# A change to a kernel

A Trainium2 kernel in Tile for eight cores. Each change is traced through the code before it is run; then its result is given, and at the end why.

## The inputs

From the reference program:

~~~python
D_MODEL = 1024
BATCH = 1
SEQ = 256
DEPTH = 2
CONV_DIM = D_MODEL // 2
CONV_WIDTH = 31
POOL_WINDOWS = (2, 4, 8, 16)
N_POOL_GROUPS = len(POOL_WINDOWS)
POOL_DIM = D_MODEL // 2
POOL_GROUP_DIM = POOL_DIM // N_POOL_GROUPS
POOL_GROUP_OUT = D_MODEL // N_POOL_GROUPS
IN_SPLITS = (CONV_DIM, 2 * CONV_DIM, 2 * CONV_DIM + POOL_DIM, 2 * CONV_DIM + POOL_DIM + D_MODEL)
IN_COLS = 2 * CONV_DIM + POOL_DIM + 2 * D_MODEL
D_FF = 2816
N_EXPERTS = 8
TOP_K = 2
D_FF_EXPERT = 3584
RMS_EPS = 1e-6
LN_EPS = 1e-5
kernel_name = "hybrid_conv_pool_gated_moe_trunk"
_drawn_inputs = setup_float32
def setup_float32(seed: int = 0) -> dict:
    key = jax.random.key(0)
    ks = iter(jax.random.split(key, 32))
    n_dense = (DEPTH + 1) // 2
    n_moe = DEPTH // 2
    f32 = jnp.float32
    def nrm(shape, scale):
        return jax.random.normal(next(ks), shape, f32) * scale
    def gain(shape):
        return 1.0 + 0.02 * jax.random.normal(next(ks), shape, f32)
    return {
        "x": nrm((BATCH, SEQ, D_MODEL), 1.0),
        "mix_norm": gain((DEPTH, D_MODEL)),
        "w_in": nrm((DEPTH, D_MODEL, IN_COLS), D_MODEL ** -0.5),
        "conv_dw": nrm((DEPTH, CONV_WIDTH, CONV_DIM), CONV_WIDTH ** -0.5),
        "conv_dw_b": nrm((DEPTH, CONV_DIM), 0.02),
        "conv_ln_g": gain((DEPTH, CONV_DIM)),
        "conv_ln_b": nrm((DEPTH, CONV_DIM), 0.02),
        "w_conv_out": nrm((DEPTH, CONV_DIM, D_MODEL), CONV_DIM ** -0.5),
        "w_pool": nrm((DEPTH, N_POOL_GROUPS, POOL_GROUP_DIM, POOL_GROUP_OUT), POOL_GROUP_DIM ** -0.5),
        "pool_scale": gain((DEPTH, D_MODEL)),
        "w_out": nrm((DEPTH, D_MODEL, D_MODEL), D_MODEL ** -0.5),
        "ffn_norm": gain((DEPTH, D_MODEL)),
        "dense_w_gate": nrm((n_dense, D_MODEL, D_FF), D_MODEL ** -0.5),
        "dense_w_up": nrm((n_dense, D_MODEL, D_FF), D_MODEL ** -0.5),
        "dense_w_down": nrm((n_dense, D_FF, D_MODEL), D_FF ** -0.5),
        "router_w": nrm((n_moe, D_MODEL, N_EXPERTS), D_MODEL ** -0.5),
        "moe_w_gate": nrm((n_moe, N_EXPERTS, D_MODEL, D_FF_EXPERT), D_MODEL ** -0.5),
        "moe_w_up": nrm((n_moe, N_EXPERTS, D_MODEL, D_FF_EXPERT), D_MODEL ** -0.5),
        "moe_w_down": nrm((n_moe, N_EXPERTS, D_FF_EXPERT, D_MODEL), D_FF_EXPERT ** -0.5),
        "final_norm": gain((D_MODEL,)),
    }
def setup_float32(seed=0):
    import zlib
    import numpy as np
    out = dict(_drawn_inputs(seed))
    spreads = {}
    factors = {}
    for name, (base, spread) in spreads.items():
        noise = np.random.default_rng([zlib.crc32(name.encode()), seed]).standard_normal(out[name].shape)
        drawn = base * np.exp(spread * noise) if base else spread * noise
        out[name] = __import__('jax').numpy.asarray(drawn.astype(out[name].dtype))
    for name, factor in factors.items():
        out[name] = (out[name] * factor).astype(out[name].dtype)
    return out
def setup_inputs():
    return {k: jnp.asarray(v).astype(jnp.bfloat16) for k, v in setup_float32(0).items()}
~~~

## The kernel

This version passes the check below. Parts that the changes do not touch are left out, as marked.

~~~python
import numpy as np
import ml_dtypes
from concourse import bass, mybir
BF = mybir.dt.bfloat16
F32 = mybir.dt.float32
I32 = mybir.dt.int32
AF = mybir.ActivationFunctionType
ALU = mybir.AluOpType
AX = mybir.AxisListType
T = 256
D = 1024
C = 96
FF = 3584
NFT = FF // 128
EIGHT = ("core_a", "core_b", "hbm")
GROUPS = [list(range(8))]
WINDOWS = (2, 4, 8, 16)
def input_shard_spec():
    return {
        "conv_dw": (None, None, EIGHT),
        "conv_dw_b": (None, EIGHT),
        "conv_ln_g": (None, EIGHT),
        "conv_ln_b": (None, EIGHT),
        "w_conv_out": (None, None, EIGHT),
        "w_pool": (None, ("core_a", "core_b"), None, "hbm"),
        "pool_scale": (None, EIGHT),
        "w_out": (None, None, EIGHT),
        "dense_w_gate": (None, None, EIGHT),
        "dense_w_up": (None, None, EIGHT),
        "dense_w_down": (None, None, EIGHT),
# ... lines 31 to 35 left out
CB = {}
CB_N = 0
def _tables():
# ... lines 39 to 62 left out
    t = np.arange(256)
    pcb = np.zeros((8, 128, 384), np.float32)
    pcf = np.zeros((8, 128, 16), np.float32)
    for c in range(8):
        w = WINDOWS[c // 2]
        d = t[None, :] - t[:, None]
        band = ((d >= 0) & (d < w)) / np.minimum(t + 1, w)[None, :] - (d == 0)
        pcb[c, :, 0:256] = band[0:128, :]
        pcb[c, :, 256:384] = band[128:, 128:]
        pcf[c, :, c] = 1.0
        pcf[c, :, 8:8 + c] = 1.0
    return cb, boff, cf, foff, pcb.astype(ml_dtypes.bfloat16), pcf
def kernel(tc, ins, outs):
    nc = tc.nc
# ... lines 77 to 83 left out
    V, A, PE, G = nc.vector, nc.scalar, nc.tensor, nc.gpsimd
# ... lines 85 to 88 left out
    const = es.enter_context(tc.sbuf_pool(name="const", bufs=1))
    late = es.enter_context(tc.sbuf_pool(name="late", bufs=1))
    work = es.enter_context(tc.sbuf_pool(name="work", bufs=2))
    ps = es.enter_context(tc.psum_pool(name="ps", bufs=6))
    psa = es.enter_context(tc.psum_pool(name="psa", bufs=2))
    gu = es.enter_context(tc.sbuf_pool(name="gu", bufs=1))
    def pst(name="pt"):
        return ps.tile([128, 512], F32, name=name, tag="ps")
    def psb(name="pb"):
        return ps.tile([128, 1024], BF, name=name, tag="ps")
    cb = const.tile([128, cb_np.shape[1]], BF, name="cb")
    cf = const.tile([128, cf_np.shape[1]], F32, name="cf")
    pcb = const.tile([128, 384], BF, name="pcb")
    pcf = const.tile([128, 16], F32, name="pcf")
    def B(n):
        o, w = boff[n]
        return cb[:, o:o + w]
    def Fc(n):
        o, w = foff[n]
        return cf[:, o:o + w]
# ... lines 109 to 111 left out
    early = early_cm.__enter__()
    def rsqrt(y, x, a):
        V.tensor_scalar(y.bitcast(I32), x.bitcast(I32), -0.5, float(0x5F375A86), ALU.mult, ALU.add)
        V.tensor_tensor(a, x, y, ALU.mult)
        V.tensor_tensor(a, a, y, ALU.mult)
        V.scalar_tensor_tensor(x, a, -10.0 / 3.0, a, ALU.add, ALU.mult)
        V.tensor_scalar(x, x, 0.375, 1.875, ALU.mult, ALU.add)
        V.tensor_tensor(y, y, x, ALU.mult)
    xt = early.tile([128, 3, D], BF, name="xt", tag="xt_wdd")
    for i in range(2):
        ld.dma_start(out=xt[:, i, :], in_=ins["x"][0, i * 128:(i + 1) * 128, :])
    A.dma_start(out=cb[:, 0:128], in_=cb_d[:, 0:128])
    xo = early.tile([128, 2, 128], BF, name="xo")
    rows = const.tile([16, 128], BF, name="rows")
    rowb = const.tile([24, 128], BF, name="rowb")
    dwr = const.tile([62, 128], BF, name="dwr")
    COL_MIX0, COL_MIX1, COL_FFN0, COL_FFN1 = 0, 8, 16, 24
    def dup(ap):
        return ap.unsqueeze(1).broadcast_to((ap.shape[0], 2, 64))
    A.dma_start(out=rows[:], in_=ins["mix_norm"][:, :].rearrange("l (k p) -> (l k) p", p=128))
    A.dma_start(out=dwr[:].rearrange("r (h c) -> r h c", h=2), in_=dup(ins["conv_dw"][:, :, :].rearrange("l k c -> (l k) c")))
    G.dma_start(out=rowb[0:16, :], in_=ins["ffn_norm"][:, :].rearrange("l (k p) -> (l k) p", p=128))
    G.dma_start(out=rowb[16:18, :], in_=ins["pool_scale"][:, :])
    for r, nm in ((18, "conv_dw_b"), (20, "conv_ln_g"), (22, "conv_ln_b")):
        G.dma_start(out=rowb[r:r + 2, :].rearrange("r (h c) -> r h c", h=2), in_=dup(ins[nm][:, :]))
    rw_b = const.tile([128, 8], BF, name="rw_b")
    G.dma_start(out=rw_b[:], in_=ins["router_w"][0, :, :])
    vf = const.tile([128, 40], F32, name="vf")
    dwf = const.tile([128, 62], F32, name="dwf")
    wi = ins["w_in"]
    def load_win1(pool):
        w = pool.tile([128, 8, 512], BF, name="win1", tag="win")
        wl = wi[1].rearrange("(k p) c -> p k c", p=128)
        for kk in (0, 4):
            k4 = slice(kk, kk + 4)
            q(w[:, k4, 0:64], wl[:, k4, bass.ds(pid * 64, 64)], 128)
            q(w[:, k4, 64:128], wl[:, k4, bass.ds(pid * 64 + 512, 64)], 128)
            q(w[:, k4, 128:256], wl[:, k4, bass.ds((pid // 2) * 128 + 1024, 128)], 256)
            q(w[:, k4, 256:384], wl[:, k4, bass.ds(pid * 128 + 1536, 128)], 256)
            q(w[:, k4, 384:512], wl[:, k4, bass.ds(pid * 128 + 2560, 128)], 256)
        return w
    def load_win(l, pool):
        w = pool.tile([128, 8, 512], BF, name=f"win{l}", tag="win")
        wl = wi[l].rearrange("(k p) c -> p k c", p=128)
        ld.dma_start(out=w[:, :, 0:64], in_=wl[:, :, bass.ds(pid * 64, 64)])
        ld.dma_start(out=w[:, :, 64:128], in_=wl[:, :, bass.ds(pid * 64 + 512, 64)])
        ld.dma_start(out=w[:, :, 128:256], in_=wl[:, :, bass.ds((pid // 2) * 128 + 1024, 128)])
        ld.dma_start(out=w[:, :, 256:384], in_=wl[:, :, bass.ds(pid * 128 + 1536, 128)])
        ld.dma_start(out=w[:, :, 384:512], in_=wl[:, :, bass.ds(pid * 128 + 2560, 128)])
        return w
    def load_rest(l, pool):
        wp = pool.tile([128, 128], BF, name=f"wp{l}")
        q(wp[:], ins["w_pool"][l, 0, :, :], 64)
        wc = pool.tile([64, 8, 128], BF, name=f"wc{l}")
        q(wc[:], ins["w_conv_out"][l].rearrange("(r p) c -> p r c", p=64), 256)
        wo = pool.tile([128, 8, 128], BF, name=f"wo{l}")
        q(wo[:], ins["w_out"][l].rearrange("(p k) c -> p k c", k=8), 256)
        return wp, wc, wo
    win = [load_win(0, early), None]
    queue = []
    def q(dst, src, kb):
        queue.append((dst, src, kb))
    def burst(inst, kb):
        first = inst
        while queue and kb > 0:
            d, sr, n = queue.pop(0)
            i = ld.dma_start(out=d, in_=sr)
            kb -= n
            if first is not None:
                tc.add_manual_dep(i.ins, first.ins.name, mybir.DependencyInfo(
                    mybir.DependencyClass.Sync, mybir.DependencyReason.DATA), reason="paced weight stream")
                first = None
# ... lines 184 to 189 left out
    wdg = early.tile([128, 8, 352], BF, name="wdg")
    for kk in range(0, 8, 2):
        q(wdg[:, kk:kk + 2, :], ins["dense_w_gate"][0].rearrange("(k p) c -> p k c", p=128)[:, kk:kk + 2, :], 176)
    STt = late.tile([128, 8, 4], F32, name="st")
    ST = [STt, STt]
    Yt = late.tile([64, 8, 2, 128], BF, name="y")
    Y = [Yt, Yt]
    Mt = late.tile([128, 8, T], BF, name="m")
    M = [Mt, Mt]
    Lp = Mt
    Xa = late.tile([128, 8, T], BF, name="x")
    Xb = Xa
    SSa = late.tile([128, 8, 2], F32, name="ss")
    SSb = SSa
    XT = Xa[:].rearrange("p r (i f) -> p r i f", i=2)
    ARt = gu.tile([128, 16, T], BF, name="ar", tag="moe_w_up6")
    AR = [Lp[:], ARt[:, 0:8, :], ARt[0:96, 8:16, :]]
    LG = late.tile([128, 8, 18], F32, name="lg")
    cc_cm = tc.collective(replica_groups=GROUPS, sems=15,
                          shared_outs=[t[:] for t in (STt, Yt, Mt, Xa, SSa, LG, ARt)])
    cc = cc_cm.__enter__()
    sem_i = [0]
    def bcast(dst, src, pat, kind="repeat", **kw):
        s = cc.sems[sem_i[0]]
        sem_i[0] += 1
        inc = cc.remote_dma_broadcast_einops(dst, src, remote_sem=s, **{kind: pat}, **kw)
        cc.wait_inc(s, inc, acquire=[dst])
    wsrc = const.tile([128, 256], BF, name="wsrc")
    V.memset(wsrc[:], 1.0)
    pwarm = psa.tile([128, 512], F32, name="pwarm", tag="psa")
    def warm(n):
        for _ in range(n):
            PE.matmul(pwarm[:, 0:256], wsrc[:, 0:128], wsrc[:], start=True, stop=True)
    warm(14)
    pv = psb("pv")
# ... lines 225 to 229 left out
    hT = early.tile([128, 8, T], BF, name="hT", tag="hT")
    ss0 = work.tile([128, 2], F32, name="ss0", bufs=1)
    hx_t = early.tile([128, 8, 352], BF, name="hx", tag="hx_wdu")
    hx = hx_t[:].rearrange("p k f -> p (k f)")[:, 0:D]
    for i in range(2):
        A.activation(hx, xt[:, i, :], AF.Square, accum_out=ss0[:, i:i + 1])
    for k in range(8):
        pt = psb()
        for i in range(2):
            PE.transpose(pt[:, i * 128:(i + 1) * 128], xt[:, i, k * 128:(k + 1) * 128], B("ident"))
        V.tensor_scalar(hT[:, k, :], pt[:, 0:T], vf[:, k:k + 1], None, ALU.mult)
    wdu = early.tile([128, 8, 352], BF, name="wdu", tag="hx_wdu")
    for kk in range(0, 8, 2):
        q(wdu[:, kk:kk + 2, :], ins["dense_w_up"][0].rearrange("(k p) c -> p k c", p=128)[:, kk:kk + 2, :], 176)
    wdd_t = early.tile([128, 3, D], BF, name="wdd", tag="xt_wdd")
    wdd = wdd_t[:].rearrange("p a b -> p (a b)")
# ... lines 246 to 253 left out
    gfin = const.tile([128, 256], BF, name="gfin")
# ... lines 255 to 258 left out
    def queue_gu(j):
        for nm, lst in (("moe_w_gate", wg_t), ("moe_w_up", wu_t)):
            t = gu.tile([128, 8, 512], BF, name=f"{nm}{j}", tag=f"{nm}{j}")
            src = ins[nm][0, 0].rearrange("(k p) c -> p k c", p=128)
            for kk in range(8):
                q(t[:, kk, :], src[:, kk, j * 512:(j + 1) * 512], 128)
            lst.append(t)
    for j in range(6):
        queue_gu(j)
    xres = const.tile([128, T], F32, name="xres0", tag="xres", bufs=2)
    gown = const.tile([128, 3], F32, name="gown")
    gtmp = const.tile([128, 8], F32, name="gtmp")
    g_mix1, g_ffn0, g_ffn1 = gown[:, 0:1], gown[:, 1:2], gown[:, 2:3]
    def prep_b():
        pv = psb("pv")
        PE.transpose(pv[:, 0:24], rowb[:], B("ident")[0:24, 0:24])
        V.tensor_copy(vf[:, 16:40], pv[:, 0:24])
    def prep_c():
        pt = psb("pxo")
        for i in range(2):
            PE.transpose(pt[:, i * 128:(i + 1) * 128], xo[:, i, :], B("ident"))
        V.tensor_copy(xres[:], pt[:, 0:T])
        for n, c0 in ((0, COL_MIX1), (1, COL_FFN0), (2, COL_FFN1)):
            V.tensor_tensor(gtmp[:], vf[:, c0:c0 + 8], pcf[:, 0:8], ALU.mult)
            V.tensor_reduce(gown[:, n:n + 1], gtmp[:], AX.X, ALU.add)
    dgs = {}
    def diag(l, ks, eng):
        if l not in dgs:
            dgs[l] = late.tile([128, 31, 128], BF, name="diag", tag="diag")
        for k in ks:
            s1 = dwf[:, l * 31 + k:l * 31 + k + 1]
            if eng is A:
                A.activation(dgs[l][:, k, :], B("ident"), AF.Copy, scale=s1)
            else:
                eng.tensor_scalar(dgs[l][:, k, :], B("ident"), s1, None, ALU.mult)
    o375 = const.tile([128, 128], F32, name="o375")
    G.memset(o375[:], 1.0)
    u2 = late.tile([128, 286], BF, name="u2", tag="u2")
    V.memset(u2[0:64, 0:30], 0.0)
    burst(None, 1150)
    def get_rstd(SS, fill=()):
        rr = work.tile([128, 8], F32, name="rr")
        if SS is None:
            ss = ss0[:]
        else:
            V.tensor_reduce(rr[:, 0:2], SS[:].rearrange("p r f -> p f r"), AX.X, ALU.add)
            ss = rr[:, 0:2]
        V.tensor_scalar(rr[:, 2:4], ss, 1.0 / D, 1e-6, ALU.mult, ALU.add)
        rt = work.tile([128, 2], F32, name="rt")
        rsqrt(rt[:], rr[:, 2:4], rr[:, 4:6])
        dr = work.tile([128, 2, 128], F32, name="dr", tag="f", bufs=4)
        pr = pst("pr")
        for i in range(2):
            V.tensor_scalar(dr[:, i, :], B("ident"), rt[:, i:i + 1], None, ALU.mult)
            PE.matmul(pr[:, i * 128:(i + 1) * 128], o375[:], dr[:, i, :], start=True, stop=True)
        rbc = work.tile([128, T], F32, name="rbc", bufs=1)
        A.activation(rbc[:], pr[:, 0:T], AF.Copy)
        return rbc, rt
    def mixer(l, X, SS):
        w = win[l]
        wp, wc, wo = rest[l]
        pab = pst("pab")
        for k in range(8):
            PE.matmul(pab[:, 0:T], w[:, k, 0:128], X[:, k, :], start=k == 0, stop=k == 7)
        if l == 0:
            diag(0, range(22, 31), G)
            diag(0, range(13, 22), A)
            diag(0, range(0, 6), V)
        rbc_t, rtok = get_rstd(SS)
        rbc = rbc_t[:]
        if l == 0:
            diag(0, range(6, 13), V)
        src = work.tile([128, T], F32, name="sab", tag="f", bufs=4)
        V.tensor_tensor(src[:], pab[:, 0:T], rbc, ALU.mult)
        th = work.tile([64, T], F32, name="th", tag="f", bufs=4)
        A.activation(th[:], src[64:128, 0:T], AF.Tanh, scale=0.5)
        V.scalar_tensor_tensor(u2[0:64, 30:286], th[:], 1.0, src[0:64, 0:T], ALU.add, ALU.mult)
        A.activation(u2[64:128, 0:158], u2[0:64, 128:286], AF.Copy)
        if l == 0:
            prep_b()
        dwb = vf[:, 34 + l:35 + l]
        def p_proj():
            pp = pst("pp")
            for i in range(2):
                for k in range(8):
                    PE.matmul(pp[:, i * 128:(i + 1) * 128], X[:, k, i * 128:(i + 1) * 128], w[:, k, 128:256],
                              start=k == 0, stop=k == 7)
            return pp
        def gates():
            pg = pst("pg")
            for q in range(2):
                for k in range(8):
                    PE.matmul(pg[:, q * T:(q + 1) * T], w[:, k, 256 + 128 * q:384 + 128 * q], X[:, k, :],
                              start=k == 0, stop=k == 7)
            return pg
        pp = p_proj()
        pg = gates() if l else None
        pk = work.tile([128, 2, 128], BF, name="pk", tag="h", bufs=6)
        sg = work.tile([128, 512], F32, name="sg", bufs=1)
        def gate_scale():
            for q in range(2):
                V.tensor_tensor(sg[:, q * T:(q + 1) * T], pg[:, q * T:(q + 1) * T], rbc, ALU.mult)
            A.activation(sg[:], sg[:], AF.Tanh, scale=0.5)
        pc = pst("pc")
        for k in range(31):
            PE.matmul(pc[:, 0:128], dgs[l][:, k, :], u2[:, k:k + 128], start=k == 0, stop=k == 30)
        for i in range(2):
            A.activation(pk[:, i, :], pp[:, i * 128:(i + 1) * 128], AF.Copy, scale=rtok[:, i:i + 1])
        if l:
            gate_scale()
        v16 = work.tile([128, 128], BF, name="v16", bufs=1)
        A.activation(v16[:], pc[:, 0:128], AF.Identity, bias=dwb)
        sq = work.tile([128, 128], BF, name="vsq", bufs=1)
        V.tensor_tensor(sq[:], v16[:], v16[:], ALU.mult)
        p2 = pst("p2")
        PE.matmul(p2[:, 0:2], v16[:], B("hsel"), start=True, stop=True)
        PE.matmul(p2[:, 2:4], sq[:], B("hsel"), start=True, stop=True)
        sts = work.tile([128, 4], F32, name="sts")
        ev = V.tensor_copy(sts[:], p2[:, 0:4])
        bcast(ST[l][:], sts[:], "R p f -> S p R f")
        burst(ev, (1000, 1100)[l])
        pvt = psa.tile([128, 1024], BF, name="pvt", tag="psa")
        PE.transpose(pvt[:, 0:128], v16[:], B("ident"))
        if l == 0:
            pg = gates()
        else:
            warm(18)
        pd = pst("pd")
        PE.matmul(pd[:, 0:256], pk[:, 0, :], pcb[:, 0:256], start=True, stop=False)
        PE.matmul(pd[:, 128:256], pk[:, 1, :], pcb[:, 256:384], start=False, stop=True)
        dts = work.tile([128, T], BF, name="dts", tag="h", bufs=6)
        A.activation(dts[:], pd[:, 0:T], AF.Copy)
        py = pst("py")
        PE.matmul(py[:, 0:T], wp[:], dts[:], start=True, stop=True)
        S4 = work.tile([128, 16], F32, name="S4", bufs=1)
        V.tensor_reduce(S4[:, 0:4], ST[l][:].rearrange("p r f -> p f r"), AX.X, ALU.add)
        mu, va, rs, sa = S4[:, 0:2], S4[:, 4:6], S4[:, 6:8], S4[:, 8:10]
        V.scalar_tensor_tensor(va, mu, -1.0, mu, ALU.mult, ALU.mult)
        V.tensor_tensor(va, S4[:, 2:4], va, ALU.add)
        V.tensor_scalar(va, va, 0.0, 1e-5, ALU.max, ALU.add)
        rsqrt(rs, va, sa)
        zt = work.tile([128, 128], BF, name="zt", bufs=1)
        for h in range(2):
            V.tensor_scalar(zt[:, 64 * h:64 * h + 64], pvt[:, 64 * h:64 * h + 64], S4[:, h:h + 1], S4[:, 6 + h:7 + h],
                            ALU.subtract, ALU.mult)
        pz = psb("pz")
        PE.transpose(pz[:, 0:128], zt[:], B("ident"))
        ys = work.tile([128, 128], BF, name="ys", bufs=1)
        ev = A.activation(ys[:], pz[:, 0:128], AF.Silu, scale=vf[:, 36 + l:37 + l], bias=vf[:, 38 + l:39 + l])
        bcast(Y[l][:], ys[:], "R (h c) t -> S c R h t", sizes=dict(h=2))
        burst(ev, (850, 850)[l])
        warm(18)
        if l == 0:
            gate_scale()
        V.tensor_scalar(sg[:], sg[:], 0.5, 0.5, ALU.mult, ALU.add)
        if l == 0:
            prep_c()
        tp = work.tile([128, T], F32, name="tp", bufs=1)
        V.scalar_tensor_tensor(tp[:], py[:, 0:T], vf[:, 32 + l:33 + l], sg[:, T:2 * T], ALU.mult, ALU.mult)
        pyc = pst("pyc")
        for r in range(8):
            PE.matmul(pyc[:, 0:T], wc[:, r, :], Y[l][:, r, :, :], start=r == 0, stop=r == 7)
        m1 = work.tile([128, T], F32, name="m1", tag="f", bufs=4)
        V.tensor_tensor(m1[:], pyc[:, 0:T], sg[:, 0:T], ALU.mult)
        ms = work.tile([128, T], BF, name="ms", tag="h", bufs=6)
        ev = V.tensor_tensor(ms[:], m1[:], tp[:], ALU.add)
        bcast(M[l][:], ms[:], "R (a k) t -> S (R a) k t", sizes=dict(k=8))
        burst(ev, (800, 800)[l])
        warm(18)
        if l == 0:
            diag(1, range(0, 12), V)
        px = pst("px")
        for r in range(8):
            PE.matmul(px[:, 0:T], wo[:, r, :], M[l][:, r, :], start=r == 0, stop=r == 7)
        return px
    def send_x(delta, xold, g, X, SS, nm, kb):
        xrg = work.tile([128, T], F32, name="xrg", tag="f", bufs=4)
        V.tensor_scalar(xrg[:], xold[:], g, None, ALU.mult)
        xg = work.tile([128, T], BF, name="xg", tag="h", bufs=6)
        V.scalar_tensor_tensor(xg[:], delta, g, xrg[:], ALU.mult, ALU.add)
        bcast(X[:], xg[:], "R p f -> S p R f")
        xnew = const.tile([128, T], F32, name=nm, tag="xres", bufs=2)
        V.tensor_tensor(xnew[:], delta, xold[:], ALU.add)
        sq = work.tile([128, T], BF, name="sq", tag="h", bufs=6)
        A.activation(sq[:], xnew[:], AF.Square)
        p1 = pst("p1")
        for i in range(2):
            PE.matmul(p1[:, i:i + 1], sq[:, i * 128:(i + 1) * 128], B("ones")[:, 0:1], start=True, stop=True)
        s1 = work.tile([128, 2], F32, name="s1")
        ev = V.tensor_copy(s1[:], p1[:, 0:2])
        bcast(SS[:], s1[:], "R p f -> S p R f")
        burst(ev, kb)
        warm(16)
        return xnew
    px = mixer(0, hT, None)
    xres1 = send_x(px[:, 0:T], xres, g_ffn0, Xa, SSa, "xres1", 4300)
    act = early.tile([128, 3, T], BF, name="act")
    pgu = []
    def wcol(w, k, m):
        return w[:, k, 0:256].rearrange("p (c s) -> p s c", s=2)[:, m, :] if m < 2 else w[:, k, 256:352]
    for m in range(3):
        n = 128 if m < 2 else 96
        pgt = pst("pgt")
        pgu.append(pgt)
        for i, w in enumerate((wdg, wdu)):
            for k in range(8):
                PE.matmul(pgt[0:n, i * T:(i + 1) * T], wcol(w, k, m), Xa[:, k, :], start=k == 0, stop=k == 7)
        if m == 0:
            rbc, _ = get_rstd(SSa)
    for m in range(3):
        n = 128 if m < 2 else 96
        gt = work.tile([128, 2, T], BF, name="gt", tag="f", bufs=4)
        V.tensor_tensor(gt[0:n], pgu[m][0:n].rearrange("p (i t) -> p i t", i=2),
                        rbc[0:n].unsqueeze(1).broadcast_to((n, 2, T)), ALU.mult)
        sl = work.tile([128, T], BF, name="sl", tag="h", bufs=6)
        A.activation(sl[0:n], gt[0:n, 0, :], AF.Silu)
        ev = V.tensor_tensor(act[0:n, m, :], sl[0:n], gt[0:n, 1, :], ALU.mult)
        bcast(AR[m], act[0:n, m, :], "R p f -> S p R f")
    burst(ev, 800)
    diag(1, range(12, 31), V)
    warm(6)
    pl = pst("pl")
    for m in range(3):
        for r in range(8):
            n = 128 if m < 2 else 96
            PE.matmul(pl[:, 0:T], wdd01[:, r, m, :] if m < 2 else wdd2[0:96, r, :], AR[m][:, r, :],
                      start=m + r == 0, stop=m + r == 9)
    xres2 = send_x(pl[:, 0:T], xres1, g_mix1, Xb, SSb, "xres2", 3200)
    xres2g = const.tile([128, T], F32, name="xres2g")
    G.tensor_scalar(xres2g[:], xres2[:], g_ffn1, None, ALU.mult)
    early_cm.__exit__(None, None, None)
    queue_gu(6)
    dn = es.enter_context(tc.sbuf_pool(name="dn", bufs=1, reuse_waits="tile"))
    wd_t = [None] * 7
    src = ins["moe_w_down"][0, 0].rearrange("(k p) c -> p k c", p=128)
    late_dn = [(4, "moe_w_gate0"), (5, "moe_w_up0"), (6, "moe_w_gate1")]
    for j in range(4):
        wd_t[j] = dn.tile([128, 4, D], BF, name=f"wdn{j}")
    def load_dn(js, h):
        for j in js:
            for kk in range(4):
                q(wd_t[j][:, kk, h * 512:h * 512 + 512], src[:, 4 * j + kk, h * 512:h * 512 + 512], 128)
    load_dn(range(4), 0)
    px = mixer(1, Xb, SSb)
    xg = work.tile([128, T], F32, name="xgf", tag="f", bufs=4)
    V.scalar_tensor_tensor(xg[:], px[:, 0:T], g_ffn1, xres2g[:], ALU.mult, ALU.add)
    xhi = work.tile([128, T], BF, name="xhi", tag="h", bufs=6)
    A.activation(xhi[:], xg[:], AF.Copy)
    x32 = const.tile([128, T], F32, name="xres3", tag="xres", bufs=2)
    V.tensor_tensor(x32[:], px[:, 0:T], xres2[:], ALU.add)
    xlo = work.tile([128, T], BF, name="xlo", tag="h", bufs=6)
    V.tensor_tensor(xlo[:], xg[:], xhi[:], ALU.subtract)
    sq32 = work.tile([128, T], BF, name="sqb", tag="h", bufs=6)
# ... lines 512 to 522 left out
    lgs = work.tile([128, 18], F32, name="lgs")
    ev = V.tensor_copy(lgs[:], plg[:, 0:18])
    bcast(LG[:], lgs[:], "R p f -> S p R f")
    xts = work.tile([128, 2, 128], BF, name="xts", tag="h", bufs=6)
    A.activation(xts[:], ptx[:, 0:256].rearrange("p (i f) -> p i f", i=2), AF.Copy)
    bcast(XT, xts[:], "R p i f -> S p R i f")
    g1 = late.tile([128, 8, 512], BF, name="g1", tag="win")
    part = g1[:, 0:4, :].rearrange("p (h i) f -> p h i f", h=2)
    pext = g1[:, 4:8, :].rearrange("p (h i) f -> p h i f", h=2)
    xbp = work.tile([128, 2, 128], BF, name="xbp", tag="h", bufs=6)
# ... lines 533 to 536 left out
    xtu = work.tile([128, 2, 128], BF, name="xtu", tag="h", bufs=6)
# ... lines 538 to 546 left out
    L = work.tile([128, 18], F32, name="L", bufs=1)
    V.tensor_reduce(L[:], LG[:].rearrange("p r f -> p f r"), AX.X, ALU.add)
    L3 = L[:].rearrange("p (i e) -> p i e", i=2)
    rt = const.tile([128, 2], F32, name="rtm")
    rx = work.tile([128, 4], F32, name="rx4")
    lo = work.tile([128, 2], F32, name="lo")
    t8 = work.tile([128, 2, 8], F32, name="t8")
    rank = work.tile([128, 2], F32, name="rank")
# ... lines 555 to 562 left out
    mkb = work.tile([128, 2], BF, name="mkb")
# ... lines 564 to 570 left out
    mr = const.tile([128, 2], F32, name="mr")
    V.scalar_tensor_tensor(mr[:], rank[:], 1.5, rt[:], ALU.is_lt, ALU.mult)
    pos = const.tile([128, 2], F32, name="pos")
    V.tensor_copy(pos[:], ppos[:, 0:2])
    cnti = const.tile([1, 1], I32, name="cnti")
    V.tensor_copy(cnti[:], ppos[0:1, 4:5])
    g2 = late.tile([128, 31, 128], BF, name="g2", tag="diag")
# ... lines 578 to 580 left out
    yo_t = late.tile([128, 512], BF, name="yo")
    yo = yo_t
    hgs = [late.tile([128, 4, C], BF, name=f"hg{q}") for q in range(2)]
    class HG:
        def __getitem__(self, ix):
            return hgs[ix[1] // 4][:, ix[1] % 4, :]
    hg = HG()
    def load_late_dn():
        for j, tg in late_dn:
            t = gu.tile([128, 8, 512], BF, name=f"wdn{j}", tag=tg)
            wd_t[j] = t[:].rearrange("p (a b) f -> p a (b f)", a=4)
        load_dn((4, 5, 6), 0)
        load_dn(range(7), 1)
        burst(None, 1 << 20)
    wcb = const.tile([128, 2], F32, name="wcb")
    def combine_weight():
        m8 = work.tile([128, 2, 8], F32, name="m8", bufs=1)
        for i in range(2):
            V.max(m8[:, i, :], L3[:, i, 0:8])
        dl = work.tile([128, 2], F32, name="dl")
        V.tensor_tensor(dl[:], lo[:], m8[:, :, 0], ALU.subtract)
        V.tensor_tensor(wcb[:], lo[:], m8[:, :, 1], ALU.subtract)
        V.tensor_tensor(dl[:], dl[:], wcb[:], ALU.add)
        V.tensor_tensor(dl[:], dl[:], rt[:], ALU.mult)
        A.activation(wcb[:], dl[:], AF.Tanh, scale=0.5)
        V.tensor_scalar(wcb[:], wcb[:], 0.5, 0.5, ALU.mult, ALU.add)
        V.scalar_tensor_tensor(wcb[:], rank[:], 1.5, wcb[:], ALU.is_lt, ALU.mult)
    def moe_pass(base, first):
        S = work.tile([128, 2, C], BF, name="S", tag="h", bufs=6)
# ... lines 610 to 621 left out
        Sw = work.tile([128, 2, C], BF, name="Sw", tag="h", bufs=6)
        pp = psa.tile([128, 1024], BF, name="pP", tag="psa")
        P = work.tile([128, 2, 128], BF, name="P", bufs=1)
        def scatter_matrix():
            if first:
                combine_weight()
            for i in range(2):
                V.tensor_scalar(Sw[:, i, :], B("iota")[:, base:base + C], pos[:, i:i + 1], wcb[:, i:i + 1],
                                ALU.is_equal, ALU.mult)
        def scatter_matrix_2():
            for i in range(2):
                PE.transpose(pp[0:C, i * 128:(i + 1) * 128], Sw[:, i, :], B("ident"))
            V.tensor_copy(P[0:C].rearrange("c i (s p) -> c i s p", s=8),
                          pp[0:C, 0:256].rearrange("c (s i p) -> c i s p", s=8, i=2))
        for m in range(NFT):
# ... lines 637 to 642 left out
            sm = work.tile([128, C], F32, name="sm")
# ... lines 644 to 653 left out
    def overflow_pass():
# ... lines 655 to 657 left out
        S = t4[:, 0:2 * N2].rearrange("p (i c) -> p i c", i=2)
        Sw = t4[:, 2 * N2:4 * N2].rearrange("p (i c) -> p i c", i=2)
        P = t4[:, 4 * N2:4 * N2 + 512].rearrange("p (u i t) -> p u i t", u=2, i=2)
# ... lines 661 to 682 left out
        with tc.For_i(0, 7, name="slots") as j:
# ... lines 684 to 686 left out
            for m in range(4):
# ... lines 688 to 693 left out
                sm = work.tile([128, N2], F32, name="sm2", tag="f", bufs=4)
                A.activation(sm[:], pm[:, 0:N2], AF.Silu)
                V.tensor_tensor(a2[:, m, :], sm[:], pm[:, N2:2 * N2], ALU.mult)
            for h in range(2):
                for u in range(2):
                    pe = psa.tile([128, 512], F32, name="pe2", tag="psa")
# ... lines 700 to 714 left out
    LFt = gu.tile([128, 8, 512], BF, name="lf", tag="moe_w_up1")
    LF = [LFt[:, 2 * h:2 * h + 2, :] for h in range(2)]
    OF = gu.tile([128, 8, 256], BF, name="of", tag="moe_w_gate2")
    A.preload_act_table_set("sqrt_and_others")
    epsf = const.tile([128, 1], F32, name="epsf")
    V.memset(epsf[:], 1e-6)
    with tc.collective(replica_groups=GROUPS, sems=3, shared_outs=[LFt[:], OF[:]]) as c2:
        pf = pst("pf")
        for h in range(2):
            hs = slice(512 * h, 512 * h + 512)
            pe = psa.tile([128, 512], F32, name="pe", tag="psa")
# ... lines 726 to 746 left out
        sqf = work.tile([128, 256], BF, name="sqf", bufs=1)
        sf = work.tile([128, 1], F32, name="sf")
# ... lines 749 to 751 left out
        rf = work.tile([128, 2], F32, name="rf")
        A.activation(rf[:, 0:1], pq[:, 0:1], AF.Sqrt, bias=epsf[:])
        V.reciprocal(rf[:, 1:2], rf[:, 0:1])
        of = work.tile([128, 256], BF, name="ofs", bufs=1)
# ... lines 756 to 763 left out
~~~

## The check

Each version is built for the chip and then run in the instruction-level simulator with its race detector on. The run must end, and the outputs must be finite and agree with the reference within bounds. A version can fail by a data race, a semaphore race, a deadlock, NaN or inf, wrong values, a read of memory that it has not written, or a refusal by the build. The simulator fills memory that was never written with NaN and refuses most reads of bytes that still belong to an earlier tile. Tile gives a tile its slot at its first write; tiles of one tag take their slots in the order in which the code first writes them, while other ready work may be reordered; a deadlock over slots is found when the kernel is built.

## Change 1, to the kernel above

~~~diff
--- before.py
+++ after.py
@@ -19,8 +19,6 @@
     return {
         "conv_dw": (None, None, EIGHT),
         "conv_dw_b": (None, EIGHT),
-        "conv_ln_g": (None, EIGHT),
-        "conv_ln_b": (None, EIGHT),
         "w_conv_out": (None, None, EIGHT),
         "w_pool": (None, ("core_a", "core_b"), None, "hbm"),
         "pool_scale": (None, EIGHT),
@@ -66,7 +64,7 @@
     for c in range(8):
         w = WINDOWS[c // 2]
         d = t[None, :] - t[:, None]
-        band = ((d >= 0) & (d < w)) / np.minimum(t + 1, w)[None, :] - (d == 0)
+        band = 0.375 * (((d >= 0) & (d < w)) / np.minimum(t + 1, w)[None, :] - (d == 0))
         pcb[c, :, 0:256] = band[0:128, :]
         pcb[c, :, 256:384] = band[128:, 128:]
         pcf[c, :, c] = 1.0
@@ -117,13 +115,29 @@
         V.scalar_tensor_tensor(x, a, -10.0 / 3.0, a, ALU.add, ALU.mult)
         V.tensor_scalar(x, x, 0.375, 1.875, ALU.mult, ALU.add)
         V.tensor_tensor(y, y, x, ALU.mult)
+    def rsqrt_f(y, x, a, fill=()):
+        fill = list(fill)
+        def f():
+            if fill:
+                fill.pop(0)()
+        V.tensor_scalar(y.bitcast(I32), x.bitcast(I32), -0.5, float(0x5F375A86), ALU.mult, ALU.add)
+        f()
+        V.tensor_tensor(a, x, y, ALU.mult)
+        f()
+        V.tensor_tensor(a, a, y, ALU.mult)
+        f()
+        V.scalar_tensor_tensor(x, a, -10.0 / 3.0, a, ALU.add, ALU.mult)
+        f()
+        V.scalar_tensor_tensor(y, x, 5.0, y, ALU.add, ALU.mult)
+        while fill:
+            f()
     xt = early.tile([128, 3, D], BF, name="xt", tag="xt_wdd")
     for i in range(2):
         ld.dma_start(out=xt[:, i, :], in_=ins["x"][0, i * 128:(i + 1) * 128, :])
     A.dma_start(out=cb[:, 0:128], in_=cb_d[:, 0:128])
     xo = early.tile([128, 2, 128], BF, name="xo")
     rows = const.tile([16, 128], BF, name="rows")
-    rowb = const.tile([24, 128], BF, name="rowb")
+    rowb = const.tile([36, 128], BF, name="rowb")
     dwr = const.tile([62, 128], BF, name="dwr")
     COL_MIX0, COL_MIX1, COL_FFN0, COL_FFN1 = 0, 8, 16, 24
     def dup(ap):
@@ -132,11 +146,12 @@
     A.dma_start(out=dwr[:].rearrange("r (h c) -> r h c", h=2), in_=dup(ins["conv_dw"][:, :, :].rearrange("l k c -> (l k) c")))
     G.dma_start(out=rowb[0:16, :], in_=ins["ffn_norm"][:, :].rearrange("l (k p) -> (l k) p", p=128))
     G.dma_start(out=rowb[16:18, :], in_=ins["pool_scale"][:, :])
-    for r, nm in ((18, "conv_dw_b"), (20, "conv_ln_g"), (22, "conv_ln_b")):
-        G.dma_start(out=rowb[r:r + 2, :].rearrange("r (h c) -> r h c", h=2), in_=dup(ins[nm][:, :]))
+    G.dma_start(out=rowb[18:20, :].rearrange("r (h c) -> r h c", h=2), in_=dup(ins["conv_dw_b"][:, :]))
+    for r, nm in ((20, "conv_ln_g"), (28, "conv_ln_b")):
+        G.dma_start(out=rowb[r:r + 8, :], in_=ins[nm][:, :].rearrange("l (j p) -> (l j) p", p=128))
     rw_b = const.tile([128, 8], BF, name="rw_b")
     G.dma_start(out=rw_b[:], in_=ins["router_w"][0, :, :])
-    vf = const.tile([128, 40], F32, name="vf")
+    vf = const.tile([128, 52], F32, name="vf")
     dwf = const.tile([128, 62], F32, name="dwf")
     wi = ins["w_in"]
     def load_win1(pool):
@@ -162,8 +177,8 @@
     def load_rest(l, pool):
         wp = pool.tile([128, 128], BF, name=f"wp{l}")
         q(wp[:], ins["w_pool"][l, 0, :, :], 64)
-        wc = pool.tile([64, 8, 128], BF, name=f"wc{l}")
-        q(wc[:], ins["w_conv_out"][l].rearrange("(r p) c -> p r c", p=64), 256)
+        wc = pool.tile([128, 4, 128], BF, name=f"wc{l}")
+        q(wc[:], ins["w_conv_out"][l].rearrange("(j p) c -> p j c", p=128), 256)
         wo = pool.tile([128, 8, 128], BF, name=f"wo{l}")
         q(wo[:], ins["w_out"][l].rearrange("(p k) c -> p k c", k=8), 256)
         return wp, wc, wo
@@ -192,8 +207,7 @@
         q(wdg[:, kk:kk + 2, :], ins["dense_w_gate"][0].rearrange("(k p) c -> p k c", p=128)[:, kk:kk + 2, :], 176)
     STt = late.tile([128, 8, 4], F32, name="st")
     ST = [STt, STt]
-    Yt = late.tile([64, 8, 2, 128], BF, name="y")
-    Y = [Yt, Yt]
+    VTt = late.tile([128, 2, 8, 64], BF, name="vt")
     Mt = late.tile([128, 8, T], BF, name="m")
     M = [Mt, Mt]
     Lp = Mt
@@ -206,7 +220,7 @@
     AR = [Lp[:], ARt[:, 0:8, :], ARt[0:96, 8:16, :]]
     LG = late.tile([128, 8, 18], F32, name="lg")
     cc_cm = tc.collective(replica_groups=GROUPS, sems=15,
-                          shared_outs=[t[:] for t in (STt, Yt, Mt, Xa, SSa, LG, ARt)])
+                          shared_outs=[t[:] for t in (STt, VTt, Mt, Xa, SSa, LG, ARt)])
     cc = cc_cm.__enter__()
     sem_i = [0]
     def bcast(dst, src, pat, kind="repeat", **kw):
@@ -233,11 +247,18 @@
     hx = hx_t[:].rearrange("p k f -> p (k f)")[:, 0:D]
     for i in range(2):
         A.activation(hx, xt[:, i, :], AF.Square, accum_out=ss0[:, i:i + 1])
+    pts = []
     for k in range(8):
         pt = psb()
         for i in range(2):
             PE.transpose(pt[:, i * 128:(i + 1) * 128], xt[:, i, k * 128:(k + 1) * 128], B("ident"))
-        V.tensor_scalar(hT[:, k, :], pt[:, 0:T], vf[:, k:k + 1], None, ALU.mult)
+        pts.append(pt)
+        if k in (3, 5, 7):
+            A.activation(hT[:, k, :], pt[:, 0:T], AF.Copy, scale=vf[:, k:k + 1])
+        elif k < 3:
+            V.tensor_scalar(hT[:, k, :], pt[:, 0:T], vf[:, k:k + 1], None, ALU.mult)
+    def ht(k):
+        V.tensor_scalar(hT[:, k, :], pts[k][:, 0:T], vf[:, k:k + 1], None, ALU.mult)
     wdu = early.tile([128, 8, 352], BF, name="wdu", tag="hx_wdu")
     for kk in range(0, 8, 2):
         q(wdu[:, kk:kk + 2, :], ins["dense_w_up"][0].rearrange("(k p) c -> p k c", p=128)[:, kk:kk + 2, :], 176)
@@ -271,8 +292,8 @@
     g_mix1, g_ffn0, g_ffn1 = gown[:, 0:1], gown[:, 1:2], gown[:, 2:3]
     def prep_b():
         pv = psb("pv")
-        PE.transpose(pv[:, 0:24], rowb[:], B("ident")[0:24, 0:24])
-        V.tensor_copy(vf[:, 16:40], pv[:, 0:24])
+        PE.transpose(pv[:, 0:36], rowb[:], B("ident")[0:36, 0:36])
+        V.tensor_copy(vf[:, 16:52], pv[:, 0:36])
     def prep_c():
         pt = psb("pxo")
         for i in range(2):
@@ -292,20 +313,22 @@
             else:
                 eng.tensor_scalar(dgs[l][:, k, :], B("ident"), s1, None, ALU.mult)
     o375 = const.tile([128, 128], F32, name="o375")
-    G.memset(o375[:], 1.0)
+    G.memset(o375[:], 0.375)
+    n375 = const.tile([128, 128], BF, name="n375")
+    G.memset(n375[:], -0.375)
     u2 = late.tile([128, 286], BF, name="u2", tag="u2")
     V.memset(u2[0:64, 0:30], 0.0)
     burst(None, 1150)
-    def get_rstd(SS, fill=()):
+    def get_rstd(SS, fill=(), before_pe=None):
         rr = work.tile([128, 8], F32, name="rr")
         if SS is None:
-            ss = ss0[:]
+            V.tensor_scalar(rr[:, 2:4], ss0[:], 1.0 / D, 1e-6, ALU.mult, ALU.add)
         else:
-            V.tensor_reduce(rr[:, 0:2], SS[:].rearrange("p r f -> p f r"), AX.X, ALU.add)
-            ss = rr[:, 0:2]
-        V.tensor_scalar(rr[:, 2:4], ss, 1.0 / D, 1e-6, ALU.mult, ALU.add)
+            V.tensor_reduce(rr[:, 2:4], SS[:].rearrange("p r f -> p f r"), AX.X, ALU.add)
         rt = work.tile([128, 2], F32, name="rt")
-        rsqrt(rt[:], rr[:, 2:4], rr[:, 4:6])
+        rsqrt_f(rt[:], rr[:, 2:4], rr[:, 4:6], fill)
+        if before_pe is not None:
+            before_pe()
         dr = work.tile([128, 2, 128], F32, name="dr", tag="f", bufs=4)
         pr = pst("pr")
         for i in range(2):
@@ -314,29 +337,10 @@
         rbc = work.tile([128, T], F32, name="rbc", bufs=1)
         A.activation(rbc[:], pr[:, 0:T], AF.Copy)
         return rbc, rt
+    xrg_a = []
     def mixer(l, X, SS):
         w = win[l]
         wp, wc, wo = rest[l]
-        pab = pst("pab")
-        for k in range(8):
-            PE.matmul(pab[:, 0:T], w[:, k, 0:128], X[:, k, :], start=k == 0, stop=k == 7)
-        if l == 0:
-            diag(0, range(22, 31), G)
-            diag(0, range(13, 22), A)
-            diag(0, range(0, 6), V)
-        rbc_t, rtok = get_rstd(SS)
-        rbc = rbc_t[:]
-        if l == 0:
-            diag(0, range(6, 13), V)
-        src = work.tile([128, T], F32, name="sab", tag="f", bufs=4)
-        V.tensor_tensor(src[:], pab[:, 0:T], rbc, ALU.mult)
-        th = work.tile([64, T], F32, name="th", tag="f", bufs=4)
-        A.activation(th[:], src[64:128, 0:T], AF.Tanh, scale=0.5)
-        V.scalar_tensor_tensor(u2[0:64, 30:286], th[:], 1.0, src[0:64, 0:T], ALU.add, ALU.mult)
-        A.activation(u2[64:128, 0:158], u2[0:64, 128:286], AF.Copy)
-        if l == 0:
-            prep_b()
-        dwb = vf[:, 34 + l:35 + l]
         def p_proj():
             pp = pst("pp")
             for i in range(2):
@@ -344,96 +348,132 @@
                     PE.matmul(pp[:, i * 128:(i + 1) * 128], X[:, k, i * 128:(i + 1) * 128], w[:, k, 128:256],
                               start=k == 0, stop=k == 7)
             return pp
-        def gates():
-            pg = pst("pg")
-            for q in range(2):
+        def gates(qs):
+            for q in qs:
                 for k in range(8):
                     PE.matmul(pg[:, q * T:(q + 1) * T], w[:, k, 256 + 128 * q:384 + 128 * q], X[:, k, :],
                               start=k == 0, stop=k == 7)
-            return pg
-        pp = p_proj()
-        pg = gates() if l else None
+        def gate_scale(q):
+            V.tensor_tensor(sg[:, q * T:(q + 1) * T], pg[:, q * T:(q + 1) * T], rbc, ALU.mult)
+            A.activation(sg[:, q * T:(q + 1) * T], sg[:, q * T:(q + 1) * T], AF.Tanh, scale=0.5)
+        pab = pst("pab")
+        for k in range(8):
+            PE.matmul(pab[:, 0:T], w[:, k, 0:128], X[:, k, :], start=k == 0, stop=k == 7)
+        if l == 0:
+            diag(0, range(23, 31), G)
+            diag(0, range(13, 18), A)
+            rbc_t, rtok = get_rstd(None, [lambda: ht(4), lambda: ht(6), lambda: diag(0, range(0, 1), V),
+                                          lambda: diag(0, range(1, 2), V)])
+            diag(0, range(2, 5), V)
+            pp = None
+        else:
+            pp = p_proj()
+            rbc_t, rtok = get_rstd(SS)
+        rbc = rbc_t[:]
+        sg = work.tile([128, 512], F32, name="sg", bufs=1)
         pk = work.tile([128, 2, 128], BF, name="pk", tag="h", bufs=6)
-        sg = work.tile([128, 512], F32, name="sg", bufs=1)
-        def gate_scale():
-            for q in range(2):
-                V.tensor_tensor(sg[:, q * T:(q + 1) * T], pg[:, q * T:(q + 1) * T], rbc, ALU.mult)
-            A.activation(sg[:], sg[:], AF.Tanh, scale=0.5)
+        src = work.tile([128, T], F32, name="sab", tag="f", bufs=4)
+        V.tensor_tensor(src[:], pab[:, 0:T], rbc, ALU.mult)
+        th = work.tile([64, T], F32, name="th", tag="f", bufs=4)
+        A.activation(th[:], src[64:128, 0:T], AF.Tanh, scale=0.5)
+        if l == 0:
+            diag(0, range(5, 7), V)
+        V.scalar_tensor_tensor(u2[0:64, 30:158], th[:, 0:128], 1.0, src[0:64, 0:128], ALU.add, ALU.mult)
+        V.scalar_tensor_tensor(u2[64:128, 0:158], th[:, 98:256], 1.0, src[0:64, 98:256], ALU.add, ALU.mult)
+        if l == 0:
+            diag(0, range(18, 23), A)
+            diag(0, range(7, 13), V)
+            prep_b()
+            pp = p_proj()
+        dwb = vf[:, 34 + l:35 + l]
+        pg = pst("pg")
+        if l:
+            gates((0,))
         pc = pst("pc")
         for k in range(31):
             PE.matmul(pc[:, 0:128], dgs[l][:, k, :], u2[:, k:k + 128], start=k == 0, stop=k == 30)
-        for i in range(2):
-            A.activation(pk[:, i, :], pp[:, i * 128:(i + 1) * 128], AF.Copy, scale=rtok[:, i:i + 1])
         if l:
-            gate_scale()
+            gate_scale(0)
         v16 = work.tile([128, 128], BF, name="v16", bufs=1)
-        A.activation(v16[:], pc[:, 0:128], AF.Identity, bias=dwb)
+        V.tensor_scalar(v16[:], pc[:, 0:128], dwb, None, ALU.add)
         sq = work.tile([128, 128], BF, name="vsq", bufs=1)
-        V.tensor_tensor(sq[:], v16[:], v16[:], ALU.mult)
+        A.activation(sq[:], pc[:, 0:128], AF.Square, bias=dwb)
+        pvt = psa.tile([128, 1024], BF, name="pvt", tag="psa")
+        PE.transpose(pvt[:, 0:128], v16[:], B("ident"))
         p2 = pst("p2")
         PE.matmul(p2[:, 0:2], v16[:], B("hsel"), start=True, stop=True)
         PE.matmul(p2[:, 2:4], sq[:], B("hsel"), start=True, stop=True)
+        vts = work.tile([128, 128], BF, name="vts", bufs=1)
+        V.tensor_copy(vts[:], pvt[:, 0:128])
+        bcast(VTt[:], vts[:].rearrange("p (h c) -> p h c", h=2), "R p h c -> S p h R c")
         sts = work.tile([128, 4], F32, name="sts")
         ev = V.tensor_copy(sts[:], p2[:, 0:4])
         bcast(ST[l][:], sts[:], "R p f -> S p R f")
         burst(ev, (1000, 1100)[l])
-        pvt = psa.tile([128, 1024], BF, name="pvt", tag="psa")
-        PE.transpose(pvt[:, 0:128], v16[:], B("ident"))
-        if l == 0:
-            pg = gates()
-        else:
-            warm(18)
+        for i in range(2):
+            A.activation(pk[:, i, :], pp[:, i * 128:(i + 1) * 128], AF.Copy, scale=rtok[:, i:i + 1])
+        gates((1,) if l else (0, 1))
         pd = pst("pd")
         PE.matmul(pd[:, 0:256], pk[:, 0, :], pcb[:, 0:256], start=True, stop=False)
         PE.matmul(pd[:, 128:256], pk[:, 1, :], pcb[:, 256:384], start=False, stop=True)
+        if l == 0:
+            gate_scale(0)
+        gate_scale(1)
         dts = work.tile([128, T], BF, name="dts", tag="h", bufs=6)
         A.activation(dts[:], pd[:, 0:T], AF.Copy)
         py = pst("py")
         PE.matmul(py[:, 0:T], wp[:], dts[:], start=True, stop=True)
+        warm(4)
         S4 = work.tile([128, 16], F32, name="S4", bufs=1)
         V.tensor_reduce(S4[:, 0:4], ST[l][:].rearrange("p r f -> p f r"), AX.X, ALU.add)
         mu, va, rs, sa = S4[:, 0:2], S4[:, 4:6], S4[:, 6:8], S4[:, 8:10]
         V.scalar_tensor_tensor(va, mu, -1.0, mu, ALU.mult, ALU.mult)
         V.tensor_tensor(va, S4[:, 2:4], va, ALU.add)
         V.tensor_scalar(va, va, 0.0, 1e-5, ALU.max, ALU.add)
-        rsqrt(rs, va, sa)
-        zt = work.tile([128, 128], BF, name="zt", bufs=1)
+        rsqrt_f(rs, va, sa)
+        dl = work.tile([128, 4, 128], BF, name="dl4", bufs=1)
         for h in range(2):
-            V.tensor_scalar(zt[:, 64 * h:64 * h + 64], pvt[:, 64 * h:64 * h + 64], S4[:, h:h + 1], S4[:, 6 + h:7 + h],
-                            ALU.subtract, ALU.mult)
-        pz = psb("pz")
-        PE.transpose(pz[:, 0:128], zt[:], B("ident"))
-        ys = work.tile([128, 128], BF, name="ys", bufs=1)
-        ev = A.activation(ys[:], pz[:, 0:128], AF.Silu, scale=vf[:, 36 + l:37 + l], bias=vf[:, 38 + l:39 + l])
-        bcast(Y[l][:], ys[:], "R (h c) t -> S c R h t", sizes=dict(h=2))
-        burst(ev, (850, 850)[l])
-        warm(18)
-        if l == 0:
-            gate_scale()
+            V.tensor_scalar(dl[:, 2 + h, :], B("ident"), S4[:, h:h + 1], S4[:, 6 + h:7 + h], ALU.mult, ALU.mult)
+        for h in range(2):
+            V.tensor_scalar(dl[:, h, :], B("ident"), S4[:, 6 + h:7 + h], 0.375, ALU.mult, ALU.mult)
+        ys = work.tile([128, 4, T], BF, name="ys", bufs=1)
+        pyc = pst("pyc")
+        pz = None
+        for j in range(4):
+            if j % 2 == 0:
+                pz = pst("pz")
+            o = (j % 2) * T
+            PE.matmul(pz[:, o:o + T], n375[:], dl[:, 2:4, :], start=True, stop=False)
+            for h in range(2):
+                PE.matmul(pz[:, o + h * 128:o + h * 128 + 128], VTt[:, h, 2 * j:2 * j + 2, :], dl[:, h, :],
+                          start=False, stop=h == 1)
+            A.activation(ys[:, j, :], pz[:, o:o + T], AF.Silu, scale=vf[:, 36 + 4 * l + j:37 + 4 * l + j],
+                         bias=vf[:, 44 + 4 * l + j:45 + 4 * l + j])
+        for j in range(4):
+            PE.matmul(pyc[:, 0:T], wc[:, j, :], ys[:, j, :], start=j == 0, stop=j == 3)
         V.tensor_scalar(sg[:], sg[:], 0.5, 0.5, ALU.mult, ALU.add)
-        if l == 0:
-            prep_c()
         tp = work.tile([128, T], F32, name="tp", bufs=1)
         V.scalar_tensor_tensor(tp[:], py[:, 0:T], vf[:, 32 + l:33 + l], sg[:, T:2 * T], ALU.mult, ALU.mult)
-        pyc = pst("pyc")
-        for r in range(8):
-            PE.matmul(pyc[:, 0:T], wc[:, r, :], Y[l][:, r, :, :], start=r == 0, stop=r == 7)
         m1 = work.tile([128, T], F32, name="m1", tag="f", bufs=4)
         V.tensor_tensor(m1[:], pyc[:, 0:T], sg[:, 0:T], ALU.mult)
         ms = work.tile([128, T], BF, name="ms", tag="h", bufs=6)
         ev = V.tensor_tensor(ms[:], m1[:], tp[:], ALU.add)
         bcast(M[l][:], ms[:], "R (a k) t -> S (R a) k t", sizes=dict(k=8))
         burst(ev, (800, 800)[l])
-        warm(18)
+        warm(14)
         if l == 0:
-            diag(1, range(0, 12), V)
+            prep_c()
+            xrg_a.append(pre_x(xres, g_ffn0))
+            diag(1, range(0, 10), V)
         px = pst("px")
         for r in range(8):
             PE.matmul(px[:, 0:T], wo[:, r, :], M[l][:, r, :], start=r == 0, stop=r == 7)
         return px
-    def send_x(delta, xold, g, X, SS, nm, kb):
-        xrg = work.tile([128, T], F32, name="xrg", tag="f", bufs=4)
+    def pre_x(xold, g):
+        xrg = work.tile([128, T], F32, name="xrg", bufs=1)
         V.tensor_scalar(xrg[:], xold[:], g, None, ALU.mult)
+        return xrg
+    def send_x(delta, xold, xrg, g, X, SS, nm, kb):
         xg = work.tile([128, T], BF, name="xg", tag="h", bufs=6)
         V.scalar_tensor_tensor(xg[:], delta, g, xrg[:], ALU.mult, ALU.add)
         bcast(X[:], xg[:], "R p f -> S p R f")
@@ -441,17 +481,18 @@
         V.tensor_tensor(xnew[:], delta, xold[:], ALU.add)
         sq = work.tile([128, T], BF, name="sq", tag="h", bufs=6)
         A.activation(sq[:], xnew[:], AF.Square)
+        warm(5)
         p1 = pst("p1")
         for i in range(2):
             PE.matmul(p1[:, i:i + 1], sq[:, i * 128:(i + 1) * 128], B("ones")[:, 0:1], start=True, stop=True)
         s1 = work.tile([128, 2], F32, name="s1")
-        ev = V.tensor_copy(s1[:], p1[:, 0:2])
+        ev = V.tensor_scalar(s1[:], p1[:, 0:2], 1.0 / D, 1e-6 / 8, ALU.mult, ALU.add)
         bcast(SS[:], s1[:], "R p f -> S p R f")
         burst(ev, kb)
-        warm(16)
+        warm(4)
         return xnew
     px = mixer(0, hT, None)
-    xres1 = send_x(px[:, 0:T], xres, g_ffn0, Xa, SSa, "xres1", 4300)
+    xres1 = send_x(px[:, 0:T], xres, xrg_a[0], g_ffn0, Xa, SSa, "xres1", 1950)
     act = early.tile([128, 3, T], BF, name="act")
     pgu = []
     def wcol(w, k, m):
@@ -467,15 +508,15 @@
             rbc, _ = get_rstd(SSa)
     for m in range(3):
         n = 128 if m < 2 else 96
-        gt = work.tile([128, 2, T], BF, name="gt", tag="f", bufs=4)
-        V.tensor_tensor(gt[0:n], pgu[m][0:n].rearrange("p (i t) -> p i t", i=2),
-                        rbc[0:n].unsqueeze(1).broadcast_to((n, 2, T)), ALU.mult)
-        sl = work.tile([128, T], BF, name="sl", tag="h", bufs=6)
-        A.activation(sl[0:n], gt[0:n, 0, :], AF.Silu)
-        ev = V.tensor_tensor(act[0:n, m, :], sl[0:n], gt[0:n, 1, :], ALU.mult)
+        gt = work.tile([128, T], F32, name="gt", tag="f", bufs=4)
+        V.tensor_tensor(gt[0:n], pgu[m][0:n, 0:T], rbc[0:n], ALU.mult)
+        A.activation(gt[0:n], gt[0:n], AF.Silu)
+        V.tensor_tensor(gt[0:n], gt[0:n], rbc[0:n], ALU.mult)
+        ev = V.tensor_tensor(act[0:n, m, :], pgu[m][0:n, T:2 * T], gt[0:n], ALU.mult)
         bcast(AR[m], act[0:n, m, :], "R p f -> S p R f")
+    xrg_b = pre_x(xres1, g_mix1)
     burst(ev, 800)
-    diag(1, range(12, 31), V)
+    diag(1, range(10, 31), V)
     warm(6)
     pl = pst("pl")
     for m in range(3):
@@ -483,7 +524,7 @@
             n = 128 if m < 2 else 96
             PE.matmul(pl[:, 0:T], wdd01[:, r, m, :] if m < 2 else wdd2[0:96, r, :], AR[m][:, r, :],
                       start=m + r == 0, stop=m + r == 9)
-    xres2 = send_x(pl[:, 0:T], xres1, g_mix1, Xb, SSb, "xres2", 3200)
+    xres2 = send_x(pl[:, 0:T], xres1, xrg_b, g_mix1, Xb, SSb, "xres2", 2900)
     xres2g = const.tile([128, T], F32, name="xres2g")
     G.tensor_scalar(xres2g[:], xres2[:], g_ffn1, None, ALU.mult)
     early_cm.__exit__(None, None, None)
~~~

### Trace

1. The hunks in order.
   - Input spec: drops the sharding of `conv_ln_g` and `conv_ln_b`.
   - Tables: `band` is scaled by 0.375.
   - `rsqrt_f`: new, ends without the 0.375 factor and interleaves `fill` callbacks.
   - `rowb` grows to 36 rows, `vf` to 52 columns; `wc` becomes [128, 4, 128].
   - `Yt` is replaced by `VTt` [128, 2, 8, 64] in `shared_outs`.
   - hT build: PSUM tiles kept in `pts`; k = 0..2 evacuated on VectorE, 3, 5, 7 on ScalarE, 4 and 6 left to `ht(k)`.
   - `prep_b`: 36 wide. `o375` holds 0.375; new `n375` holds -0.375.
   - `get_rstd`: uses `rsqrt_f`, gains `before_pe`, takes pre-scaled sums.
   - `mixer`: reordered; broadcasts VT, ST and M; the normalised, SiLU-activated conv output is rebuilt on every core.
   - `pre_x`/`send_x`: `xrg` split off, SS pre-scaled. The dense FFN applies `rbc` in two places.

2. Spec and row loads. The two layer-norm inputs are now read whole: `ins[nm][:, :].rearrange("l (j p) -> (l j) p", p=128)` on [2, 512] gives 8 rows. Rows 20..27 hold the gain and 28..35 the bias. After `V.tensor_copy(vf[:, 16:52], pv[:, 0:36])` the gain sits in columns 36..43 and the bias in 44..51. The reads `vf[:, 36 + 4 * l + j...]` and `vf[:, 44 + 4 * l + j...]` reach 43 and 51. `conv_dw_b` stays at 34..35 and the pool scale at 32..33. These indices agree.

3. The 0.375 factor. With x = a² - (10/3)a, the old form is y·(0.375x + 1.875) = 0.375·y·(x + 5). The new form is y·(x + 5), so 0.375 is owed. For `rbc` it comes from `o375`, for `pk` from `band`, for the conv norm from `S4[:, 6 + h:7 + h], 0.375`, and for its mean term from `n375`. Each printed use is paid once.

4. hT, PSUM slots. The loop makes eight `psb` tiles over six slots of tag `ps`. Can the held tiles 4 and 6 block the loop? Tile 6 needs an earlier slot, and tiles 0..3 all have evacuations issued inside the loop. Tiles 4 and 6 then hold two slots until `ht(4)` and `ht(6)`, while `pab` and `pr` find others free. Slots do not deadlock here.

5. hT, contents. The writers of `hT[:, k, :]` are traced by k.
   - k = 0, 1, 2: `elif k < 3: V.tensor_scalar(hT[:, k, :], ...)`, in the loop.
   - k = 3, 5, 7: `A.activation(hT[:, k, :], ...)`, in the loop.
   - k = 4: neither branch is taken (4 is not in (3, 5, 7), and 4 < 3 is false). Only `pts.append(pt)` runs.
   - k = 6: the same.

   So the loop leaves slices 4 and 6 of `hT` unwritten. `def ht(k)` only defines their writer. Who calls it, and is that before the first read?

6. First read of hT. `px = mixer(0, hT, None)` enters `mixer` with X = hT. After the definitions, the first executed lines are `pab = pst("pab")` and `for k in range(8): PE.matmul(pab[:, 0:T], w[:, k, 0:128], X[:, k, :], start=k == 0, stop=k == 7)`. Trip 0 reads slice 0, written. Trip 4 reads `hT[:, 4, :]`, trip 6 reads `hT[:, 6, :]`, trip 7 reads a written slice. Only after this loop does the code reach `get_rstd(None, [lambda: ht(4), lambda: ht(6), ...])`, whose callbacks run inside `rsqrt_f`, after its first and second VectorE instructions. The calls to `ht` therefore come after the matmuls in code order.

7. Can scheduling rescue this? Dependencies follow the access history in traced order. When trip 4 is traced, slice 4 has no earlier writer, so the matmul gets no wait on `ht(4)`. When `ht(4)` is traced, the matmul is an earlier reader of the same bytes, so the edge runs the other way: `ht(4)` must wait for it. Reordering keeps that edge, so on every schedule the matmul reads first.

8. Could the bytes have been written otherwise? `hT` is created just before the loop, in the hunk's printed context, with its own tag `hT`; the printed lines show no other tile of that tag. The left-out lines 246 to 258 follow the loop and are unchanged; nothing printed shows a write of hT there, and in the old version all eight slices were already complete at that point. `before_pe`, a hook in `get_rstd`, is passed by no printed caller, so it supplies nothing either. Slices 4 and 6 are unwritten at the read.

9. Consequence. Trips 4 and 6 multiply unwritten columns, which the simulator holds as NaN, and accumulate into all 256 columns of `pab`. Were no check to stop the run, NaN would from there pass through `src`, `u2` and `pc`. The root event is the read in trip 4 of the first projection.

10. Rest of the mixer. `u2[64:128, 0:158]` takes `th[:, 98:256]` and `src[0:64, 98:256]`: u2 position 128 corresponds to sample 98, and 158 elements end at 255. `pc` reads up to `u2[:, 30:158]`, covered in both halves. Both SBUF inputs start at partition 0, the same quadrant. The diag ranges 0..12, 13..17, 18..22 and 23..30 cover 31 taps, all issued before `pc`. For l = 0 `pp` is filled by `p_proj()` after `ht`, so its reads of slices 4 and 6 would be ordered.

11. VT and the pz groups. `VTt[:, h, 2 * j:2 * j + 2, :]` is [128, 128], with channel order 64R + c matching `wc`'s `(j p)`. In `pz`, the second group (o = 256) starts after the first group's last matmul, so the bits its `start=True` clears belong to a finished sum. The Trainium skill's PSUM page says such a start clears status bits of the whole bank, not data, so the first group's values survive until its SiLU read.

12. Semaphores. Each mixer makes three broadcasts (VT, ST, M) where it made three before (ST, Y, M), so the 15 semaphores are used the same number of times.

13. send_x and the FFN. Each core adds `1e-6 / 8`, and eight terms sum to 1e-6. `xrg` has one buffer; `xrg_b` is made after `xrg_a`'s only consumer in `send_x`. The new FFN form up·silu(g·r)·r equals the old product. `pre_x` is defined before `mixer(0, ...)` is called.

14. Weighing. The moved PSUM evacuations leave one clear fault: `hT[:, 4, :]` is read by the first projection before `ht(4)` writes it, and `hT[:, 6, :]` likewise. It is certain on every schedule and comes near the start of the run. Whether a checker names the unwritten read or the NaN it produces is the only ambiguity; the read comes first. The expected outcome is a failure by reading memory never written.

Verdict before the run: it reads memory that it has not written, or goes out of bounds (chance of passing: 3 in 100).

### Result

The version read memory that it had not written, or went out of bounds.

~~~text
concourse.bass_interp.WorkerFailure: Worker process crashed during simulation: 1 (exit code 1), 2 (exit code 1), 3 (exit code 1), 4 (exit code 1), 5 (exit code 1), 6 (exit code 1), 7 (exit code 1), 8 (exit code 1)
Worker 1 raised RuntimeError: Attempt to read data for sbuf tensor hT_196 (id: 31) accessed memory that's uninitialized
(The other workers' errors are in this exception's `raised`, and on stderr.)
~~~

## Trying a fix

Steps 5 to 7 found this fault: worker 1's uninitialized read of `hT_196` is the `pab` loop reading slices 4 and 6. A repair must trace `ht(4)` and `ht(6)` before that loop; the unused `before_pe` hook does so and keeps the held evacuations.

~~~diff
--- before.py
+++ after.py
@@ -358,14 +358,16 @@
             A.activation(sg[:, q * T:(q + 1) * T], sg[:, q * T:(q + 1) * T], AF.Tanh, scale=0.5)
         pab = pst("pab")
-        for k in range(8):
-            PE.matmul(pab[:, 0:T], w[:, k, 0:128], X[:, k, :], start=k == 0, stop=k == 7)
+        def ab_proj():
+            for k in range(8):
+                PE.matmul(pab[:, 0:T], w[:, k, 0:128], X[:, k, :], start=k == 0, stop=k == 7)
         if l == 0:
             diag(0, range(23, 31), G)
             diag(0, range(13, 18), A)
             rbc_t, rtok = get_rstd(None, [lambda: ht(4), lambda: ht(6), lambda: diag(0, range(0, 1), V),
-                                          lambda: diag(0, range(1, 2), V)])
+                                          lambda: diag(0, range(1, 2), V)], before_pe=ab_proj)
             diag(0, range(2, 5), V)
             pp = None
         else:
+            ab_proj()
             pp = p_proj()
             rbc_t, rtok = get_rstd(SS)
~~~

`rsqrt_f` runs all four callbacks before `before_pe`, so all eight slices have writers when `ab_proj` is traced, and the matmuls wait for them. Slots stay safe: tiles 4 and 6 leave four of six, and `pab` is still first written before `pr`. Layer 1 keeps its order. The remaining risk is a fault later in the large rewrite, such as the smaller bursts against left-out queue entries, which the early crash would have hidden. Chance of passing: 87 in 100.

The patched version passed the check.

The run confirms that all eight slices of `hT` have writers before the first projection is traced; the patched version was not run on a chip. The patch cures the fault and keeps the deferred evacuations. Trips 5 and 7 of the layer 0 projection now queue behind trip 4, which waits for `ht(4)`. Calling `ht(4)` and `ht(6)` above the loop would also mend it. The `ht` calls are not the only repair, as the try's "must" suggests: writing slices 4 and 6 in the transposing loop, as before the change, would also do. The feared shortfall from the smaller bursts did not appear. No hunk was tested alone.

## Why change 1 failed

Tile derives dependencies from the traced access history, so a read waits only for writers traced above it; a writer traced below becomes a later write that waits for the read. Before the change, the transposing loop itself wrote every slice of `hT`, ahead of `mixer(0, hT, None)`.

A chip would be harmed: the matmul would take whatever bytes SBUF held there, and `pab` would be wrong with no error needed. That follows from the code; not run.

The trace in hindsight. The forecast was right. Steps 5 to 7 decided it. The message names `hT`, as step 14 expected, and settles its doubt whether the read or the NaN is reported: the read is. One detail is false: step 8 puts the creation of `hT` in the hunk's printed context, but that hunk begins at `hx = hx_t[:]`; the line `hT = early.tile(...)` is printed only in the kernel, a few lines higher. The conclusion does not turn on it. Recounted: gain columns 36..43, bias 44..51, taps 0..30, `98:256` is 158 wide, three broadcasts per mixer before and after. Step 8 leaned partly on lines 246 to 258 (all but line 254 left out), judged from the old loop that wrote all eight slices; the message bears that out. Step 8 also noticed that no caller passes `before_pe`, the hook that the patched version uses.

To carry over. When a loop that filled every slice of a buffer is split so that some slices are written by deferred callbacks, list the writer of each slice and check that each callback runs, in traced order, before the first read of that slice. The order of the calls counts, not where the lines stand: in the patch the matmuls of `ab_proj` are printed above the `get_rstd` call but traced after the `ht` callbacks.
